# A change to a kernel

A Trainium2 kernel in raw Bass. Each change is traced through the code before it is run; then its result is given, and at the end why.

## The inputs

From the reference program:

~~~python
D_MODEL = 1024
BATCH = 1
SEQ = 256
DEPTH = 1
HEAD_DIM = 64
NSA_HEADS = D_MODEL // 128
NSA_KV_HEADS = 2
NSA_GROUP = NSA_HEADS // NSA_KV_HEADS
CMP_LEN = 32
CMP_STRIDE = 16
CMP_HIDDEN = 4 * HEAD_DIM
SLC_BLOCK = 64
SLC_TOPN = 16
WINDOW = 512
Q_BLOCK = 128
NSA_BRANCHES = 3
POOL_WINDOWS = (2, 4, 8, 16)
POOL_WIDTH = D_MODEL // 4
POOL_GROUP_DIM = POOL_WIDTH // 4
CONV_WIDTH = D_MODEL // 4
CONV_K = 3
N_BRANCHES = 3
NSA_Q_DIM = NSA_HEADS * HEAD_DIM
NSA_KV_DIM = 6 * NSA_KV_HEADS * HEAD_DIM
NSA_GATE_DIM = NSA_HEADS * NSA_BRANCHES
MERGE_GATE_DIM = N_BRANCHES * D_MODEL
IN_SIZES = (NSA_Q_DIM, NSA_KV_DIM, NSA_GATE_DIM, POOL_WIDTH, CONV_WIDTH, CONV_WIDTH, CONV_WIDTH, MERGE_GATE_DIM)
IN_DIM = NSA_Q_DIM + NSA_KV_DIM + NSA_GATE_DIM + POOL_WIDTH + 3 * CONV_WIDTH + MERGE_GATE_DIM
N_EXPERT_GROUPS = 4
EXPERTS_PER_GROUP = 8
N_EXPERTS = N_EXPERT_GROUPS * EXPERTS_PER_GROUP
EXPERT_TOP_K = 2
D_EXPERT = D_MODEL // 4
RMS_EPS = 1e-6
NEG_INF = -1e30
def setup_inputs(seed: int = 0) -> dict:
    key = jax.random.key(seed)
    ks = jax.random.split(key, 24)
    nrm = lambda k, shape, s: jax.random.normal(k, shape, jnp.float32) * s
    L, D = DEPTH, D_MODEL
    return {
        'x': nrm(ks[0], (BATCH, SEQ, D), 1.0),
        'norm1_g': 1.0 + nrm(ks[1], (L, D), 0.02),
        'w_in': nrm(ks[2], (L, D, IN_DIM), D ** -0.5),
        'cmp_pe': nrm(ks[3], (L, 2, CMP_LEN, HEAD_DIM), 0.1),
        'cmp_w1': nrm(ks[4], (L, 2, CMP_LEN * HEAD_DIM, CMP_HIDDEN), (CMP_LEN * HEAD_DIM) ** -0.5),
        'cmp_w2': nrm(ks[5], (L, 2, CMP_HIDDEN, HEAD_DIM), CMP_HIDDEN ** -0.5),
        'w_nsa_proj': nrm(ks[6], (L, NSA_Q_DIM, D), NSA_Q_DIM ** -0.5),
        'pool_w': nrm(ks[7], (L, len(POOL_WINDOWS), POOL_GROUP_DIM, POOL_GROUP_DIM), POOL_GROUP_DIM ** -0.5),
        'pool_scale': 1.0 + nrm(ks[8], (L, POOL_WIDTH), 0.02),
        'w_pool_proj': nrm(ks[9], (L, POOL_WIDTH, D), POOL_WIDTH ** -0.5),
        'conv_w': nrm(ks[10], (L, CONV_K, CONV_WIDTH), CONV_K ** -0.5),
        'w_conv_proj': nrm(ks[11], (L, CONV_WIDTH, D), CONV_WIDTH ** -0.5),
        'w_o': nrm(ks[12], (L, D, D), D ** -0.5),
        'norm2_g': 1.0 + nrm(ks[13], (L, D), 0.02),
        'router_group_w': nrm(ks[14], (L, D, N_EXPERT_GROUPS), D ** -0.5),
        'router_group_b': nrm(ks[15], (L, N_EXPERT_GROUPS), 0.01),
        'router_expert_w': nrm(ks[16], (L, D, N_EXPERTS), D ** -0.5),
        'router_expert_b': nrm(ks[17], (L, N_EXPERTS), 0.01),
        'expert_w1': nrm(ks[18], (L, N_EXPERTS, D, D_EXPERT), D ** -0.5),
        'expert_w3': nrm(ks[19], (L, N_EXPERTS, D, D_EXPERT), D ** -0.5),
        'expert_w2': nrm(ks[20], (L, N_EXPERTS, D_EXPERT, D), D_EXPERT ** -0.5),
        'final_norm_g': 1.0 + nrm(ks[21], (D,), 0.02),
    }
def setup_inputs(seed=0):
    import zlib
    import numpy as np
    out = dict(_drawn_inputs(seed))
    spreads = {}
    factors = {'pool_scale': 4.603,
     'router_group_b': 48.552,
     'router_expert_b': 28.335,
     'final_norm_g': 7.575,
     'cmp_pe': 5.253,
     'norm2_g': 3.387}
    for name, (base, spread) in spreads.items():
        noise = np.random.default_rng([zlib.crc32(name.encode()), seed]).standard_normal(out[name].shape)
        drawn = base * np.exp(spread * noise) if base else spread * noise
        out[name] = __import__('jax').numpy.asarray(drawn.astype(out[name].dtype))
    for name, factor in factors.items():
        out[name] = (out[name] * factor).astype(out[name].dtype)
    return out
~~~

## The kernel

This version passes the check below. Parts that the changes do not touch are left out, as marked.

~~~python
from contextlib import ExitStack
import concourse.bass as bass
from concourse import mybir
ALU = mybir.AluOpType
ACT = mybir.ActivationFunctionType
AX = mybir.AxisListType
F32 = mybir.dt.float32
F32R = mybir.dt.float32r
I32 = mybir.dt.int32
P = 128
D = 1024
T = 256
NT = T // P
KT = D // P
# ... lines 15 to 27 left out
HID = D // 4
HT = HID // P
QC = D // 4
NQT = D // QC
# ... lines 32 to 35 left out
NB = NE // EB
EPS = 1e-6
NEG = -1e30
SLOT = 2048
# ... lines 40 to 47 left out
N_CHUNKS = CH_WO + 2
VGC = 2 * P + GATES
HALF = D // 2
PROJ = 2 * HALF
# ... lines 52 to 61 left out
NQ = NQ1 + NQ2
ROUND = 4
NC = ROUND * NQ
ECHUNK = EB * 2 * HID
# ... lines 66 to 72 left out
PR_PS = PR_G1 + KT
PR_CW = PR_PS + 2
PR_PE = PR_CW + 2 * CONV_K
PR_G2 = PR_PE + CMP_LEN
PR_N = PR_G2 + KT
K_ID = 0
K_DIST = K_ID + P
K_CB = K_DIST + 3 * P
K_CM = K_CB + NT * HEADS * 16
K_IC = K_CM + NT * 16
K_TRI = K_IC + 2 * T
K_ONE = K_TRI + P
K_IOTA = K_ONE + P
K_SL = K_IOTA + CAP
K_RK = K_SL + HEADS
K_FOLD = K_RK + PER_GROUP
K_CAP = K_FOLD + 32
# ... lines 90 to 96 stand in the diff
            start[name] = (nc.sbuf_base + 31) // 32 * 32
            return ctx.enter_context(nc.sbuf_tensor(name, shape, dt))
        def over(name, shape, base, at=0):
            return nc.alloc_sbuf_tensor_at(name, shape, F32, offset=start[base] + 4 * at)
        def sem(name):
            return ctx.enter_context(nc.semaphore(name))
        bank = [ctx.enter_context(nc.psum_tensor(f"bank{i}", [P, 512], F32)) for i in range(8)]
        h = sb("h", [P, NT, D])
        con = sb("con", [P, K_N])
        prm = sb("prm", [P, PR_N])
        ring = sb("ring", [P, SLOTS, SLOT])
        stat = sb("stat", [P, 64])
        part = {s: over(f"part{s}", [P, SLOT], "ring", s * SLOT) for s in range(SET_A, SET_B + 4)}
        xs = over("xs", [P, NT, D], "ring", SLOT_PROJHI * SLOT)
        xhi = over("xhi", [P, KT, T], "ring", SLOT_XHI * SLOT)
        xlo = over("xlo", [P, KT, T], "ring", SLOT_XLO * SLOT)
        merged = over("merged", [P, NT, D], "ring", SLOT_MERGED * SLOT)
# ... lines 114 to 133 left out
        wg = sb("wg", [P, 2, P])
# ... lines 135 to 174 left out
        xn2 = att[:, 0:NT * D].rearrange("p (t d) -> p t d", t=NT)
        fin = xn2
        xgT = kv[:].rearrange("p (k s) -> p k s", k=KT)
        yN = over("yN", [P, D], "gab")[:]
# ... lines 179 to 185 left out
        lg, gap1, key1, first, left, gap2, key2, second_of, both = [
            qflat[:, 448 + NT * NE // 2 + 32 + i * NT * RC:448 + NT * NE // 2 + 32 + (i + 1) * NT * RC] if i < 6 else
            qflat[:, (i - 6) * NT * RC:(i - 5) * NT * RC] for i in range(9)]
# ... lines 189 to 196 left out
        g2b = con[:, K_DIST:K_DIST + D]
        fing = con[:, K_DIST:K_DIST + D]
        ident = con[:, K_ID:K_ID + P]
        dist = con[:, K_DIST:K_DIST + 3 * P]
        tri = con[:, K_TRI:K_TRI + P]
        ones = con[:, K_ONE:K_ONE + P]
        iota = con[:, K_IOTA:K_IOTA + CAP]
        cbias = con[:, K_CB:K_CB + NT * HEADS * 16].rearrange("p (a c) -> p a c", c=16)
        cmask = con[:, K_CM:K_CM + NT * 16].rearrange("p (t c) -> p t c", c=16)
        icnt = con[:, K_IC:K_IC + 2 * T].rearrange("p (a t) -> p a t", a=2)
        rk8 = con[:, K_RK:K_RK + PER_GROUP]
        fold = con[:, K_FOLD:K_FOLD + 32]
        fold2 = con[:, K_FOLD2:K_N]
        steps_of_cap = con[:, K_CAP:K_CAP + MAXPASS]
        x_in = [sem(f"x_in{t}") for t in range(NT)]
        ident_in = sem("ident_in")
        con_in = sem("con_in")
# ... lines 214 to 219 stand in the diff
        expert_in = [sem(f"expert_in{i}") for i in range(SLOTS // 2)]
        last_half_in = sem("last_half_in")
        last_in = sem("last_in")
        single_in = sem("single_in")
        expert_used = sem("expert_used")
        passes_done = sem("passes_done")
        out_done = sem("out_done")
        dve_step = sem("dve_step")
        zeros_set = sem("zeros_set")
        ssq_done = sem("ssq_done")
        rstd_done = sem("rstd_done")
        pool_step = sem("pool_step")
        warm_done = sem("warm_done")
        hi_done = sem("hi_done")
        split_done = sem("split_done")
        scaled = sem("scaled")
# ... lines 236 to 250 left out
        mix_full = sem("mix_full")
# ... lines 252 to 300 left out
        xn2_done = sem("xn2_done")
# ... lines 302 to 342 left out
        def per_row(ap):
            return ap.unsqueeze(2).to_broadcast([P, NT * ROWS, PER_GROUP])
        def flat(ap):
            n = len(ap.shape) - 1
            names = ["a", "b", "c", "d"][:n]
            return ap.rearrange(f"p {' '.join(names)} -> p ({' '.join(names)})") if n > 1 else ap
# ... lines 349 to 368 left out
        def have_high(act, n, half):
            landed(act, n, half)
            c = floats(n)
            nc.scalar.copy(high(n, half)[:, 0:c].bitcast(F32R), raw(n, half)[:, 0:c]).then_inc(hi_done, 1)
# ... lines 373 to 378 left out
        def columns(p):
            return slice(*PIECES[p])
# ... lines 381 to 389 left out
        def _(sp):
# ... lines 391 to 399 left out
            def front_chunk(n, half):
# ... lines 401 to 403 left out
                sp.dma_start(raw(n, half)[:, 0:c], front[n, half, :, 0:c]).then_inc(chunk_in[slot(n, half)], 16)
            def projections(i):
                if i >= 2:
                    sp.wait_ge(y_full, NT * (i - 1))
                sp.dma_start(proj(i), projs[i]).then_inc(proj_in[i % 2], 16)
            def single(c):
                return experts[c // NQ, c % NQ // 2, :, c % 2 * ECHUNK:(c % 2 + 1) * ECHUNK]
# ... lines 411 to 415 left out
            sp.dma_start(ident, consts[:, K_ID:K_ID + P]).then_inc(ident_in, 16)
            pieces = front.rearrange("n h p c -> n h (p c)")[CH_Q].rearrange("h (q p c) -> h q p c", q=2, p=P)
# ... lines 418 to 420 left out
            sp.dma_start(con[:, P:], consts[:, P:]).then_inc(con_in, 16)
# ... lines 422 to 480 left out
            for c in range(SLOTS + SINGLES, NC - 2, 2):
                sp.wait_ge(expert_used, earlier(c + 1) + 1)
                sp.dma_start(slots_of(c), experts[c // NQ, c % NQ // 2]).then_inc(expert_in[AT[c] // 2], 16)
            ends = experts.rearrange("(r b) q p c -> r b q (p c)", b=ROUND)[:, ROUND - 1, NQ // 2 - 1]
# ... lines 485 to 498 left out
            rounds = experts.rearrange("(r b) q p c -> r b q p c", b=ROUND)
# ... lines 500 to 508 left out
            for half, t in ((0, 0), (0, 1), (1, 0)):
                c = slice(half * HALF, (half + 1) * HALF)
# ... lines 511 to 514 left out
        def _(pool):
# ... lines 516 to 544 left out
            step(nc.gpsimd.tensor_tensor(rw[:], rw[:], prm[:, PR_G2:PR_G2 + KT].unsqueeze(2).to_broadcast([P, KT, HD]), ALU.mult))
            for n in range(2):
                pool.wait_ge((poolT_done, conv_done)[n], 1)
                step(nc.gpsimd.tensor_copy(mixhi[:, 512 * n:512 * n + 512].bitcast(F32R), flat(mixed[:, n])))
                nc.gpsimd.tensor_tensor(mixlo[:, 512 * n:512 * n + 512].bitcast(F32R), flat(mixed[:, n]), mixhi[:, 512 * n:512 * n + 512],
                                        ALU.subtract).then_inc(mix_split, 1)
            pool.wait_ge(vec_in, 16)
            for half in range(2):
                c = slice(half * HALF, (half + 1) * HALF)
                for t in range(NT):
                    pool.wait_ge(h_done, NT * half + t + 1)
                    nc.gpsimd.tensor_tensor(xn2[:, t, c], h[:, t, c], g2b[:, c], ALU.mult).then_inc(gained2, 1)
            half_means(4, 24, NT, rstd_done)
            pool.wait_ge(comb_in, 1)
            step(nc.gpsimd.tensor_tensor(of_tile(c1)[:, :, 1:ROWS], of_tile(weight)[:, :, 1:ROWS],
                                         first.rearrange("p (t c) -> p t c", t=NT)[:, :, 0:GROUPS], ALU.mult))
            step(nc.gpsimd.tensor_tensor(of_tile(c2)[:, :, 1:ROWS], of_tile(c1)[:, :, 1:ROWS], of_tile(e2)[:, :, 1:ROWS], ALU.mult))
            for t in range(NT):
                for share, c, oh in ((share1, c1, first), (share2, c2, second_of)):
                    ins = nc.gpsimd.tensor_tensor(share[:, t].rearrange("p (g e) -> p g e", g=GROUPS),
                                                  rows(oh)[:, t * ROWS + 1:(t + 1) * ROWS],
                                                  of_tile(c)[:, t, 1:ROWS].unsqueeze(2).to_broadcast([P, GROUPS, PER_GROUP]), ALU.mult)
            step(ins)
# ... lines 568 to 574 stand in the diff
            pool.wait_ge(means_done, 3)
            nc.gpsimd.tensor_tensor(stat[:, 30:32], stat[:, 28:30], stat[:, 32:34], ALU.pow).then_inc(rstd_last, 1)
        @block.scalar
        def _(act):
            for s1 in (hT_done, yn_done):
                act.sem_inc(s1, 1)
            act.dma_start(prm[:], params).then_inc(prm_in, 16)
            act.wait_ge(zeros_set, 9)
            nc.scalar.activation(squares[:, 0:2], stat[:, 32:34], ACT.Square).then_inc(warm_done, 1)
            act.wait_ge(warm_done, 1)
            for t in range(NT):
                act.wait_ge(x_in[t], 16)
                nc.scalar.activation(squares[:, t * D:(t + 1) * D], h[:, t], ACT.Square,
                                     scale=D ** -0.5, accum_out=stat[:, t:t + 1]).then_inc(ssq_done, 1)
            def q_high(half, pair):
                if pair < 2:
                    act.wait_ge(first_in[half], 16)
# ... lines 592 to 594 left out
                nc.scalar.copy(hi.bitcast(F32R), r).then_inc(hi_done, 1)
# ... lines 596 to 615 left out
            act.dma_start(flat(cw2[:]), small).then_inc(small_in, 16)
            act.dma_start(flat(wg[:]), wgrp).then_inc(small_in, 16)
            act.dma_start(flat(rw[:]), routerw).then_inc(small_in, 16)
            act.dma_start(rb[:], routerb.to_broadcast([P, RC])).then_inc(small_in, 16)
            have_high(act, CH_KV, 1)
            for half in range(2):
                have_high(act, CH_VG, half)
                act.wait_ge(q_full, half + 1)
                nc.scalar.mul(flat(qT[:, 2 * half:2 * half + 2]), bank[4 + half][:], HD ** -0.5).then_inc(q_done, 1)
            have_high(act, CH_UH, 0)
            act.wait_ge(kk_full, 1)
            nc.scalar.copy(flat(kT), bank[1][:]).then_inc(kk_done, 1)
            have_high(act, CH_UH, 1)
            act.wait_ge(vg_full, 1)
            for t in range(NT):
                nc.scalar.copy(vN[:, :, t], bank[2 + t][:, 0:2 * P].rearrange("p (b c) -> p b c", b=2))
# ... lines 632 to 634 left out
            for a in range(2):
                if a:
                    have_high(act, CH_BC, 1)
                    act.wait_ge(h_full, 1)
                    nc.scalar.copy(flat(convh), bank[1][:]).then_inc(ch_done, 1)
                act.wait_ge(hidp_full, 2 * a + 2)
                nc.scalar.copy(hidp[:, a], bank[6 + a][:, 0:2 * P]).then_inc(hidp_done, 1)
            have_high(act, CH_MG, 0)
            have_high(act, CH_MG, 1)
            def projection_high(i):
# ... lines 645 to 647 left out
                nc.scalar.copy(projhi[:, i % 2].bitcast(F32R), proj(i)).then_inc(projhi_done, 1)
# ... lines 649 to 658 left out
            def take_pT(n):
# ... lines 660 to 662 left out
                nc.scalar.copy(sPT[:, n % 2], bank[6][:, 0:3 * P]).then_inc(pT_done, 1)
# ... lines 664 to 667 left out
                elif n > 0:
                    act.wait_ge(merge_done, NT * (n - 1) + t + 1)
                else:
                    act.wait_ge(conv_done, 1)
                dst = gates[t + (NT if n == N_G - 1 else 0)]
                nc.scalar.activation(dst, bank[t][:], ACT.Tanh, scale=0.5).then_inc(g_done, 1)
            for i in range(N_LOOP):
                exps(4 * i)
                exps(4 * i + 1)
                have_high(act, CH_MG + i + 1, 0)
                take_pT(4 * i)
                have_high(act, CH_MG + i + 1, 1)
                gate_tanh(i, 0)
                take_pT(4 * i + 1)
                exps(4 * i + 2)
                exps(4 * i + 3)
# ... lines 684 to 689 stand in the diff
                    projection_high(i + 1)
                take_pT(4 * i + 3)
            have_high(act, CH_MG + 5, 0)
            act.wait_ge(scT_full, 1)
            nc.scalar.copy(scT[:, 0:T], bank[5][:, 0:T])
            nc.scalar.copy(scT[:, T:2 * T], bank[7][:, 0:T]).then_inc(scT_done, 1)
            have_high(act, CH_MG + 5, 1)
            act.wait_ge(csub_done, 1)
            nc.scalar.activation(pcx, pcx, ACT.Exp).then_inc(cexp_done, 1)
            gate_tanh(4, 0)
            gate_tanh(4, 1)
            have_high(act, CH_NSA, 0)
            act.wait_ge(pcT_full, 1)
            nc.scalar.copy(flat(pcT), bank[7][:]).then_inc(pcT_done, 1)
            have_high(act, CH_NSA, 1)
            for n in range(2):
                act.wait_ge(o_done, n + 1)
                nc.scalar.activation(flat(ohi[:, 2 * n:2 * n + 2]).bitcast(F32R), flat(oT[:, 2 * n:2 * n + 2]), ACT.Copy,
                                     scale=0.5).then_inc(ohi_done, 1)
            gate_tanh(5, 0)
# ... lines 710 to 716 stand in the diff
                               bank[(6, 4)[a] + t][:].rearrange("p (k q) -> p k q", q=P)).then_inc(mhi_done, 1)
            have_high(act, CH_WO, 1)
            merged_high(0, 0)
            merged_high(0, 1)
            have_high(act, CH_WO + 1, 0)
            have_high(act, CH_WO + 1, 1)
            merged_high(1, 0)
            merged_high(1, 1)
            def square(n):
                t, half = n % 2, n // 2
                act.wait_ge(h_done, n + 1)
                if n == 3:
                    act.wait_ge(ssq_done, NT + 1)
                scratch = (qflat[:, 0:512], qflat[:, 512:1024], vflat, qflat[:, 0:512])[n]
                nc.scalar.activation(scratch, h[:, t, half * 512:(half + 1) * 512], ACT.Square,
                                     scale=D ** -0.5, accum_out=stat[:, 4 + n:5 + n]).then_inc(ssq_done, 1)
            def h2T_part(n):
                act.wait_ge(h2T_full, n + 1)
                nc.scalar.copy(h2T[n], bank[4 + n][:]).then_inc(h2T_done[n // 2], 1)
            square(0)
            square(1)
            square(2)
            h2T_part(0)
            h2T_part(2)
            square(3)
            act.wait_ge(lgT_full, 1)
            nc.scalar.copy(lgT, bank[0][:, 0:T]).then_inc(lgT_done, 1)
            act.wait_ge(gained2, 2 * NT)
# ... lines 745 to 756 stand in the diff
            def hidden(after):
                act.wait_ge(hid1_full, after)
                nc.scalar.activation(sl1, bank[0][:, 0:HID], ACT.Silu).then_inc(silu_done, 1)
                act.wait_ge(hT_full, after)
                nc.scalar.copy(flat(hT), bank[1][:, 0:HT * P]).then_inc(hT_done, 1)
            def second_copy(after, p):
                act.wait_ge(ye_full, after * NP + (p + 1))
                act.wait_ge(cmb_done, after)
                nc.scalar.activation(yN[:, columns(p)].bitcast(F32R), second_out(p, slice(0, P)), ACT.Copy, scale=share).then_inc(yn_done, 1)
            act.wait_ge(xg_full, 1)
            nc.scalar.copy(flat(xgT[:, 0:2]), bank[4][:, 0:2 * P]).then_inc(xg0_done, 1)
            act.wait_ge(passes_done, 1)
            passes = act.value_load(npass[0:1, 0:1], min_val=1, max_val=MAXPASS)
            with act.Fori(0, passes * NB - 1) as b:
                hidden(b + 1)
                for p in range(NP):
# ... lines 773 to 775 left out
            def last_square(n, t):
                p, c, scratch = ((1, slice(0, 512), (kv[:, 512:1024], qflat[:, 0:512])), (2, columns(2), (sl1, hN)),
# ... lines 778 to 780 left out
                nc.scalar.activation(scratch[t], h[:, t, c], ACT.Square,
                                     scale=D ** -0.5, accum_out=stat[:, 12 + NT * n + t:13 + NT * n + t]).then_inc(ssq_done, 1)
# ... lines 783 to 796 left out
            for half in range(2):
                c = slice(half * 512, (half + 1) * 512)
                nc.scalar.activation(fin[:, 1, c], fin[:, 1, c], ACT.Copy, scale=stat[:, 31:32]).then_inc(act_fin, 1)
            act.wait_ge(act_fin, 2)
            act.dma_start(out[P:2 * P, HALF:D], fin[:, 1, HALF:D]).then_inc(out_done, 16)
        @block.vector
        def _(dve):
# ... lines 804 to 811 left out
            def scale_x(t, half):
                dve.wait_ge(rstd_done, t + 1)
                c = slice(half * HALF, (half + 1) * HALF)
# ... lines 815 to 854 left out
            for a in range(2):
                for g in range(KVG):
                    src = shf[:, a, g, 0:CMP_STRIDE * (NCMP + 1)].rearrange("p (c j z) -> p j c z", j=CMP_STRIDE // 2, z=2)
                    for hi in range(2):
                        ins = nc.vector.tensor_tensor(
                            fpe[:, a, 8 * hi:8 * hi + 8, g * NCMP:(g + 1) * NCMP],
                            src[:, :, hi:hi + NCMP, 0],
                            prm[:, PR_PE + 16 * a + 8 * hi:PR_PE + 16 * a + 8 * hi + 8].unsqueeze(2).to_broadcast([P, 8, NCMP]),
# ... lines 863 to 889 left out
            def scores(n):
# ... lines 891 to 895 left out
                step(nc.vector.scalar_tensor_tensor(sS[:, u % 2], dist, con[:, K_SL + i + g * REP:K_SL + i + g * REP + 1],
# ... lines 897 to 910 left out
            def merge(n, t):
                dve.wait_ge(g_done, NT * n + t + 1)
                dve.wait_ge(y_full, NT * n + t + 1)
                cols = slice(HALF, D) if n in (2, 3, 5) else slice(0, HALF)
# ... lines 915 to 925 left out
            def convolved():
# ... lines 927 to 938 left out
                nc.vector.scalar_tensor_tensor(flat(convT), flat(convT), 0.5, bank[2][:], ALU.mult, ALU.mult).then_inc(conv_done, 1)
            def mixed_pool():
                dve.wait_ge(mix_full, 1)
# ... lines 942 to 953 left out
            def gelu_product():
                dve.wait_ge(tanh_done, 1)
                for g in range(KVG):
                    c = slice(g * NCMP, (g + 1) * NCMP)
# ... lines 958 to 1003 left out
            nc.vector.tensor_tensor(pcx, pcx, pcs[:, 0].unsqueeze(2).to_broadcast([P, NT * HEADS, 16]),
# ... lines 1005 to 1011 left out
            step(nc.vector.tensor_tensor(pcx, pcx, pcs[:, 3].unsqueeze(2).to_broadcast([P, NT * HEADS, 16]), ALU.mult))
            for t in range(NT):
                a = slice(t * HEADS, (t + 1) * HEADS)
                ins = nc.vector.tensor_tensor(pc[:, a, 0:16], pcx[:, a], cmask[:, t].unsqueeze(1).to_broadcast([P, HEADS, 16]), ALU.mult)
            ins.then_inc(pc_done, 1)
            have_low(dve, CH_NSA, 0)
            for n in range(2):
                dve.wait_ge(oc_full, n + 1)
                o = flat(oT[:, 2 * n:2 * n + 2])
                nc.vector.tensor_tensor(o, o, bank[4 + n][:], ALU.add).then_inc(o_done, 1)
            for n in range(2):
                dve.wait_ge(ohi_done, n + 1)
                nc.vector.scalar_tensor_tensor(flat(olo[:, 2 * n:2 * n + 2]).bitcast(F32R), flat(oT[:, 2 * n:2 * n + 2]), 0.5,
                                               flat(ohi[:, 2 * n:2 * n + 2]), ALU.mult, ALU.subtract).then_inc(oT_done, 1)
# ... lines 1026 to 1058 left out
            rk = rk8.unsqueeze(1).to_broadcast([P, NT * ROWS, PER_GROUP])
# ... lines 1060 to 1075 left out
            nc.vector.tensor_tensor(mask.rearrange("p t (g e) -> p t g e", g=GROUPS),
                                    both.rearrange("p (t r e) -> p t r e", t=NT, r=ROWS)[:, :, 1:ROWS],
                                    first.rearrange("p (t c) -> p t c", t=NT)[:, :, 0:GROUPS].unsqueeze(3).to_broadcast([P, NT, GROUPS, PER_GROUP]),
# ... lines 1079 to 1083 left out
            step(nc.vector.tensor_tensor(of_tile(weight), of_tile(weight), total[:, 0:NT].unsqueeze(2).to_broadcast([P, NT, ROWS]), ALU.mult))
# ... lines 1085 to 1093 left out
            def select_tokens(of, bb):
                nc.vector.tensor_tensor(sel, iota.unsqueeze(1).unsqueeze(1).to_broadcast([P, NT, EB, CAP]),
                                        of[:, :, bass.ds(bb * EB, EB)].unsqueeze(3).to_broadcast([P, NT, EB, CAP]),
                                        ALU.is_equal).then_inc(sel_step, 1)
            def select_weights(b, bb):
                dve.wait_ge(sel_step, b + 1)
                dve.wait_ge(comb_ready, 1)
                nc.vector.tensor_tensor(selw, sel, comb[:, :, bass.ds(bb * EB, EB)].unsqueeze(3).to_broadcast([P, NT, EB, CAP]),
# ... lines 1102 to 1105 left out
            def gathered(b):
                dve.wait_ge(xg_full, b * 2 + 2 + 1)
                nc.vector.tensor_copy(flat(xgT[:, 4:8]), bank[3][:]).then_inc(xg1_done, 1)
# ... lines 1109 to 1111 left out
            def through(b):
                dve.wait_ge(silu_done, b + 1)
                nc.vector.tensor_tensor(hN, sl1, bank[0][:, HID:2 * HID], ALU.mult).then_inc(hn_done, 1)
                def low_part(p):
                    dve.wait_ge(yn_done, b * NP + (p + 1) + 1)
                    nc.vector.scalar_tensor_tensor(low_out(p).bitcast(F32R), second_out(p, slice(0, P)), share, yN[:, columns(p)],
# ... lines 1118 to 1128 left out
            select_tokens(ranks, 0)
            count_passes()
            step(nc.vector.tensor_copy(rank, ranks))
            dve.wait_ge(xg_full, 2)
            nc.vector.tensor_copy(flat(xgT[:, 2:4]), bank[5][:, 0:2 * P]).then_inc(xg1_done, 1)
            select_weights(0, 0)
            dve.wait_ge(passes_done, 1)
            passes = dve.value_load(npass[0:1, 0:1], min_val=1, max_val=MAXPASS)
            with dve.Fori(0, passes) as rnd:
                with dve.Fori(0, NB - 1) as bb:
                    b = rnd * NB + bb
                    gathered(b)
                    select(b + 1, bb + 1)
                    through(b)
                b = rnd * NB + (NB - 1)
                gathered(b)
                nc.vector.tensor_scalar(rank, rank, float(CAP), None, ALU.subtract).then_inc(rank_done, 1)
# ... lines 1146 to 1152 stand in the diff
            nc.vector.scalar_tensor_tensor(stat[:, 28:30], stat[:, 12:14], EPS, stat[:, 14:16], ALU.add, ALU.add).then_inc(means_done, 1)
            for n in (2, 3):
                dve.wait_ge(ssq_done, 3 * NT + (n + 1) * NT)
                dve.wait_ge(means_done, n - 1)
                nc.vector.tensor_tensor(stat[:, 28:30], stat[:, 28:30], stat[:, 12 + NT * n:14 + NT * n], ALU.add).then_inc(means_done, 1)
            dve.wait_ge(rstd_last, 1)
            for half in range(2):
                c = slice(half * 512, (half + 1) * 512)
                nc.vector.scalar_tensor_tensor(fin[:, 0, c], h[:, 0, c], stat[:, 30:31], fing[:, c], ALU.mult, ALU.mult).then_inc(dve_fin, 1)
        @block.tensor
# ... lines 1163 to 1171 stand in the diff
            for t in range(NT):
                for k in range(KT):
                    if k % 4 == 0:
                        pe.wait_ge(scaled, 2 * t + k // 4 + 1)
                    ins = nc.tensor.transpose(xT(k)[:, t * P:(t + 1) * P], xs[:, t, k * P:(k + 1) * P], ident)
                    if t == NT - 1:
                        ins.then_inc(xT_full, 1)
            def product(dst, whi, wlo, ahi, alo, start, stop):
                mm(dst, whi, ahi, start=start, stop=False)
                mm(dst, whi, alo, start=False, stop=False)
                return mm(dst, wlo, ahi, start=False, stop=stop)
            def parts(n, half, c):
                return [w[:, 0:floats(n)].bitcast(F32R).rearrange("p (k c) -> p k c", c=c) for w in (high(n, half), low(n, half))]
            def split(n, half):
                pe.wait_ge(split_done, splits(n, half))
            XH, XL = xhi[:].bitcast(F32R), xlo[:].bitcast(F32R)
            def channels(dst, w, c0, ks=range(KT), last=KT - 1, ahi=XH, alo=XL):
# ... lines 1189 to 1211 left out
            for t in range(NT):
                for k in range(KT):
                    w = parts(CH_VG, k // 4, VGC)
                    cols = slice(t * P, (t + 1) * P)
                    mm(bank[2 + t][:, 0:VGC], XH[:, k, cols], w[0][:, k % 4], start=(k == 0), stop=False)
                    mm(bank[2 + t][:, 0:VGC], XH[:, k, cols], w[1][:, k % 4], start=False, stop=False)
                    ins = mm(bank[2 + t][:, 0:VGC], XL[:, k, cols], w[0][:, k % 4], start=False, stop=(k == KT - 1))
            ins.then_inc(vg_full, 1)
            def compress(a):
                for half in range(2):
                    landed(pe, (CH_CK, CH_CV)[a], half)
                    w = raw((CH_CK, CH_CV)[a], half).rearrange("p (j c) -> p j c", j=8)
                    for j in range(8):
                        r = slice(32 * (j % 4), 32 * (j % 4) + 32)
                        ins = mm(bank[6 + a][r, 0:2 * P], fpe[:, a, 8 * half + j], w[:, j],
# ... lines 1227 to 1240 left out
            for a in range(2):
                for ht in range(2):
                    c = 32 * (2 * a + ht)
                    ins = mm(bank[7][:, c:c + 32], hidp[:, a, ht * P:(ht + 1) * P], fold, start=True, stop=True)
# ... lines 1245 to 1247 left out
            for a in range(2):
                ins = mm(bank[6][:, a * T:(a + 1) * T], wg[:, a], pooled[:, a], start=True, stop=True)
            ins.then_inc(mix_full, 1)
# ... lines 1251 to 1253 left out
            def s_unit(n):
                i, u = n // 4, n % 4
                g, b = u % 2, u // 2
                rows = slice(g * HD, (g + 1) * HD)
                if n >= 2:
                    pe.wait_ge(s_max, n - 1)
                for t in range(NT):
                    ins = mm(bank[4 + u % 2][:, t * P:(t + 1) * P + t * P], qT[rows, i, t * P:(t + 1) * P],
                             kT[rows, b, 0:(t + 1) * P], start=True, stop=True)
                ins.then_inc(s_full, 1)
            def t_unit(n):
# ... lines 1265 to 1269 left out
                for c in range(3):
                    ins = nc.tensor.transpose(bank[6][:, c * P:(c + 1) * P], sP[:, n % 2, c * P:(c + 1) * P], ident)
                ins.then_inc(pT_full, 1)
            def pv_units(i, b):
# ... lines 1274 to 1278 left out
                for kt in range(NT):
                    for g in range(KVG):
                        d = slice(g * HD, (g + 1) * HD)
                        q, p = (slice(0, T), slice(0, T)) if kt == 0 else (slice(P, T), slice(2 * P, 3 * P))
                        ins = mm(bank[7][d, q], vN[:, b, kt, d], sPT[:, g, p], start=(b == 0 and kt == 0), stop=(b == 1 and kt == 1))
                ins.then_inc(pv_full, 1)
            def gate(n, half, t):
# ... lines 1286 to 1288 left out
                whi, wlo = parts(CH_MG + n, half, HALF)
                cols = slice(t * P, (t + 1) * P)
                for k in range(4):
                    kk = 4 * half + k
                    mm(bank[t][:], XH[:, kk, cols], whi[:, k], start=(kk == 0), stop=False)
                    mm(bank[t][:], XH[:, kk, cols], wlo[:, k], start=False, stop=False)
                    ins = mm(bank[t][:], XL[:, kk, cols], whi[:, k], start=False, stop=(kk == KT - 1))
# ... lines 1296 to 1299 left out
            def mixed_part(n, t):
# ... lines 1301 to 1306 left out
                cols = slice(t * P, (t + 1) * P)
                for k in range(2):
                    mm(bank[2 + t][:], ahi[:, k, cols], whi[:, k], start=(k == 0), stop=False)
                    mm(bank[2 + t][:], ahi[:, k, cols], wlo[:, k], start=False, stop=False)
                    ins = mm(bank[2 + t][:], alo[:, k, cols], whi[:, k], start=False, stop=(k == 1))
# ... lines 1312 to 1331 left out
            for g in range(KVG):
                for ht in range(2):
                    mm(bank[4][g * HD:(g + 1) * HD, 0:16], cw2[:, ht], hidT[:, ht, g, 0:16], start=(ht == 0), stop=(ht == 1))
            for g in range(KVG):
                for r in range(REP):
                    for ht in range(2):
                        ins = mm(bank[4][32 * r:32 * r + 32, 64 + g * HD:64 + (g + 1) * HD], hidT[:, 2 + ht, g], cw2[:, 2 + ht],
# ... lines 1339 to 1343 left out
            for g in range(KVG):
                rows = slice(g * HD, (g + 1) * HD)
                for r in range(REP):
                    ins = mm(bank[(5, 7)[g]][32 * r:32 * r + 32, 0:T], kcT[rows], qT[rows, r], start=True, stop=True)
# ... lines 1348 to 1351 left out
            for t in range(NT):
                for g in range(KVG):
                    ins = nc.tensor.transpose(bank[6][:, (2 * t + g) * P:(2 * t + g + 1) * P], scT[:, g * T + t * P:g * T + (t + 1) * P], ident)
# ... lines 1355 to 1359 left out
            for t in range(NT):
                for g in range(KVG):
                    src = pc[:, t * HEADS + g * REP:t * HEADS + (g + 1) * REP].rearrange("p a c -> p (a c)")
                    ins = nc.tensor.transpose(bank[7][:, (2 * t + g) * P:(2 * t + g + 1) * P], src, ident)
# ... lines 1364 to 1366 left out
            for r in range(REP):
                for g in range(KVG):
                    ins = mm(bank[4 + r // 2][g * HD:(g + 1) * HD, (r % 2) * T:(r % 2 + 1) * T], vbd[:, g, r * HD:(r + 1) * HD],
# ... lines 1370 to 1375 left out
            def nsa(a, t):
# ... lines 1377 to 1379 left out
                whi, wlo = parts(CH_NSA, a, HALF)
                dst = bank[(2, 4)[a] + t][:]
                cols = slice(t * P, (t + 1) * P)
                OH, OL = ohi.bitcast(F32R), olo.bitcast(F32R)
                for r in range(REP):
                    mm(dst, OH[:, r, cols], whi[:, r], start=(r == 0), stop=False)
                    mm(dst, OH[:, r, cols], wlo[:, r], start=False, stop=False)
                    ins = mm(dst, OL[:, r, cols], whi[:, r], start=False, stop=(r == REP - 1))
                ins.then_inc(y_full, 1)
            def merged_turned(a):
                for t in range(NT):
                    pe.wait_ge(merge_done, NT * (N_LOOP + a) + t + 1)
                    for k in range(4):
                        c = (4 * a + k) * P
                        ins = nc.tensor.transpose(bank[(6, 4)[a] + t][:, k * P:(k + 1) * P], merged[:, t, c:c + P], ident)
                    ins.then_inc(tr_full, 1)
            def output(n, k):
                t, half = n % 2, n // 2
                whi, wlo = parts(CH_WO + k // 4, k // 2 % 2, D)
                cols, wc = slice(t * P, (t + 1) * P), slice(half * 512, (half + 1) * 512)
                MH, ML = mhi[:, k].bitcast(F32R), mlo[:, k].bitcast(F32R)
                mm(bank[n][:], MH[:, cols], whi[:, k % 2, wc], start=(k == 0), stop=False)
                mm(bank[n][:], MH[:, cols], wlo[:, k % 2, wc], start=False, stop=False)
                return mm(bank[n][:], ML[:, cols], whi[:, k % 2, wc], start=False, stop=(k == KT - 1))
# ... lines 1404 to 1417 left out
                if j < 3:
                    ins.then_inc(wo_used, 1)
                if j == 0:
                    merged_turned(1)
            for k in range(KT):
                pe.wait_ge(h_done, 2 + 2 * (k // 4))
                for t in range(NT):
                    ins = nc.tensor.transpose(bank[4 + k // 2][:, (k % 2) * T + t * P:(k % 2) * T + (t + 1) * P],
                                              h[:, t, k * P:(k + 1) * P], ident)
                if k % 2:
                    ins.then_inc(h2T_full, 1)
            pe.wait_ge(small_in, 64)
            for k in range(KT):
                pe.wait_ge(h2T_done[k // 4], 2)
                ins = mm(bank[0][HD * (k % 2):HD * (k % 2) + HD, 0:T], rw[:, k], h2T[k // 2][:, (k % 2) * T:(k % 2 + 1) * T], start=(k < 2), stop=(k >= KT - 2))
            ins.then_inc(lgT_full, 1)
            pe.wait_ge(lgT_done, 1)
# ... lines 1435 to 1441 stand in the diff
            for t in range(NT):
                ins = mm(bank[6][:, 0:NE], ones, mask[:, t], start=(t == 0), stop=(t == NT - 1))
            ins.then_inc(count_full, 1)
            def expert(j, q, e):
                return ring[:, AT[j * NQ + q], e * 512:(e + 1) * 512]
            def second_weights(j, p, ht, e):
                c0, c1 = PIECES[p]
                w = ring[:, AT[j * NQ + NQ1 + c0 // QC], HT * EB * (c0 % QC):HT * EB * (c0 % QC + c1 - c0)]
                return w.rearrange("p (a c) -> p a c", c=c1 - c0)[:, ht * EB + e]
            def have_expert(j, q):
                c = j * NQ + q
                if SLOTS <= c < SLOTS + SINGLES and c % 2 == 0:
                    pe.wait_ge(single_in, 16 * (SINGLES // 2))
                if c == NC - 1:
                    pe.wait_ge(last_in, bb * 16 + 16)
                else:
                    pe.wait_ge(expert_in[AT[c] // 2], bb * (16 * len(HELD[AT[c]])) + 16 * (turn(c) + 2))
            def gather(*ks):
                for k in ks:
                    for t in range(NT):
                        ins = mm(bank[2 + k // 4][:, (k % 4) * P:(k % 4 + 1) * P], xn2[:, t, k * P:(k + 1) * P],
                                 flat(sel[:, t]), start=(t == 0), stop=(t == NT - 1))
                    if k % 4 == 3:
                        ins.then_inc(xg_full, 1)
            pe.wait_ge(xn2_done, NT)
            pe.wait_ge(sel_step, 1)
            for k in range(4):
                for t in range(NT):
                    ins = mm(bank[4 + k // 2][:, (k % 2) * P:(k % 2 + 1) * P], xn2[:, t, k * P:(k + 1) * P],
                             flat(sel[:, t]), start=(t == 0), stop=(t == NT - 1))
# ... lines 1472 to 1475 left out
            with pe.Fori(0, passes * (NB // ROUND)) as bb:
                for j in range(ROUND):
                    b = bb * ROUND + j
                    pe.wait_ge(hn_done, b + 1)
                    for q in range(NQ1):
# ... lines 1481 to 1489 left out
                        for e in range(EB):
                            ins = mm(bank[0][CAP * e:CAP * (e + 1)], xgT[:, q, CAP * e:CAP * (e + 1)],
# ... lines 1492 to 1496 left out
                        if q == 2:
                            pe.wait_ge(sel_done, b + 1)
                            pe.wait_ge(hT_done, b + 1)
                            for t in range(NT):
                                ins = nc.tensor.transpose(bank[1][:, t * P:(t + 1) * P], flat(selw[:, t]), ident)
# ... lines 1502 to 1511 left out
                    for k in range(HT):
                        ins = nc.tensor.transpose(bank[1][:, k * P:(k + 1) * P], hN[:, k * P:(k + 1) * P], ident)
# ... lines 1514 to 1517 left out
                    def second(p):
# ... lines 1519 to 1522 left out
                        for ht in range(HT):
                            for e in range(EB):
                                ins = mm(second_out(p, slice(CAP * e, CAP * (e + 1))), hT[:, ht, CAP * e:CAP * (e + 1)],
                                         second_weights(j, p, ht, e), start=(ht == 0), stop=(ht == HT - 1))
                        ins.then_inc(ye_full, 1)
                    def combine(p):
# ... lines 1529 to 1531 left out
                        for t in range(NT):
                            pe.wait_ge(add_done, b * (NT * NP) + (NT * p + t + 6))
                            picked = cmbT[:, t * P:(t + 1) * P].bitcast(F32R)
                            mm(combined(p, t), picked, yN[:, columns(p)].bitcast(F32R), start=True, stop=False)
                            mm(combined(p, t), picked, low_out(p).bitcast(F32R), start=False, stop=True).then_inc(comb_done, 1)
# ... lines 1537 to 1551 left out
def constants():
    import numpy as np
    c = np.zeros((P, K_N), np.float32)
    q = np.arange(P)[:, None]
    far = np.float32(-1e34)
    c[:, K_ID:K_ID + P] = np.eye(P)
    key = np.arange(P)[None, :]
    c[:, K_DIST:K_DIST + P] = np.where(key <= q, key - q, far)
    key = np.arange(2 * P)[None, :]
    c[:, K_DIST + P:K_DIST + 3 * P] = np.where(key <= q + P, key - (q + P), far)
    c[:, K_TRI:K_TRI + P] = (q < np.arange(P)[None, :]) + TAKEN * np.eye(P)
    c[:, K_ONE:K_ONE + P] = 1.0
    c[:, K_IOTA:K_IOTA + CAP] = TAKEN + np.arange(CAP)
    slopes = 2.0 ** (-8.0 * np.arange(1, HEADS + 1) / HEADS)
    for t in range(NT):
        d = t * P + q - (np.arange(16)[None, :] * CMP_STRIDE + CMP_LEN - 1)
        ok = (d >= 0) & (np.arange(16)[None, :] < NCMP)
        c[:, K_CM + t * 16:K_CM + (t + 1) * 16] = ok
        for hd in range(HEADS):
            o = K_CB + (t * HEADS + hd) * 16
            c[:, o:o + 16] = np.where(ok, -slopes[hd] * d, far)
    tt = np.arange(T)
    for a in range(2):
        for g in range(2):
            c[g * HD:(g + 1) * HD, K_IC + a * T:K_IC + (a + 1) * T] = 1.0 / np.minimum(tt + 1, POOL_WINDOWS[2 * a + g])
    c[:, K_SL:K_SL + HEADS] = slopes
    c[:, K_FOLD:K_FOLD + 32] = q % 32 == np.arange(32)[None, :]
    c[:, K_CAP:K_CAP + MAXPASS] = CAP * np.arange(MAXPASS)
    c[:, K_FOLD2:K_N] = q % HD == np.arange(RC)[None, :]
    c[:, K_RK:K_RK + PER_GROUP] = PER_GROUP - np.arange(PER_GROUP)
    return c
def kernel(**inputs):
    import numpy as np
    import concourse.bacc as bacc
    from concourse.bass_utils import run_bass_kernel_spmd as run
    a = {k: np.asarray(v) for k, v in inputs.items()}
    def tiles(w):
        return w.reshape(-1, P, w.shape[1]).transpose(1, 0, 2).reshape(P, -1)
# ... lines 1590 to 1593 left out
    wq = w_in[:, 0:o_kv].reshape(D, KVG, REP, HD).transpose(0, 2, 1, 3).reshape(D, HEADS * HD)
    front = np.zeros((N_CHUNKS, 2, P, SLOT), np.float32)
    def put(n, w, by_columns=True):
        for half, part in enumerate(np.split(w, 2, axis=1 if by_columns else 0)):
            part = tiles(part)
            front[n, half, :, 0:part.shape[1]] = part
    def gate(i, c0, n):
        return w_in[:, o_m + i * D + c0:o_m + i * D + c0 + n]
    k_cmp, v_cmp, k_slc, v_slc, k_win, v_win = (w_in[:, o_kv + P * i:o_kv + P * (i + 1)] for i in range(6))
    put(CH_Q, wq)
    front[CH_Q] = front[CH_Q].reshape(2, P, 2, SLOT // 2).transpose(0, 2, 1, 3).reshape(2, P, SLOT)
    put(CH_KV, np.concatenate([k_cmp, v_cmp, k_slc, k_win], axis=1))
    put(CH_VG, np.concatenate([v_slc, v_win, w_in[:, o_gate:o_u]], axis=1), False)
# ... lines 1607 to 1610 left out
    for i, (m, c0) in enumerate(((1, 0), (2, 0), (1, HALF), (2, HALF), (0, 0), (0, HALF))):
        put(CH_MG + i, gate(m, c0, HALF), False)
    projs = np.stack([tiles(a[("w_pool_proj", "w_conv_proj")[i % 2]][0][:, HALF * (i // 2):HALF * (i // 2 + 1)])
                      for i in range(N_LOOP)])
    put(CH_NSA, a["w_nsa_proj"][0].reshape(KVG, REP, HD, D).transpose(1, 0, 2, 3).reshape(HEADS * HD, D))
    for i in range(2):
        put(CH_WO + i, a["w_o"][0][512 * i:512 * i + 512], False)
    params = np.concatenate([
        a["norm1_g"][0].reshape(KT, P), a["pool_scale"][0].reshape(2, P), a["conv_w"][0].reshape(2 * CONV_K, P),
        a["cmp_pe"][0].reshape(CMP_LEN, P), a["norm2_g"][0].reshape(KT, P)]).T
    wgrp = np.zeros((P, 2, P), np.float32)
    for g in range(4):
        o = (g % 2) * HD
        wgrp[o:o + HD, g // 2, o:o + HD] = a["pool_w"][0, g]
    w1 = a["expert_w1"][0].reshape(NB, EB, NQ1, P, HID)
    w3 = a["expert_w3"][0].reshape(NB, EB, NQ1, P, HID)
    w2 = a["expert_w2"][0].reshape(NB, EB, HT, P, NQT, QC)
    experts = np.concatenate([
        np.concatenate([w1, w3], axis=4).transpose(0, 2, 3, 1, 4).reshape(NB, NQ1, P, ECHUNK),
        w2.transpose(0, 4, 3, 2, 1, 5).reshape(NB, NQ2, P, ECHUNK)], axis=1)
    halves = experts[:, NQ - 1].reshape(NB, P, HT * EB, 2, QC // 2).transpose(0, 1, 3, 2, 4).copy()
    experts[:, NQ - 1] = halves.reshape(NB, P, ECHUNK)
    ends = np.stack([experts[:, NQ - 2], halves.transpose(0, 2, 1, 3, 4).reshape(NB, P, ECHUNK)], axis=1).reshape(NB, P, 2 * ECHUNK)
    experts = experts.reshape(NB, NQ // 2, 2, P, ECHUNK).transpose(0, 1, 3, 2, 4).reshape(NB, NQ // 2, P, 2 * ECHUNK)
    experts[ROUND - 1::ROUND, NQ // 2 - 1] = ends[ROUND - 1::ROUND]
    arrays = {
        "x": a["x"][0],
        "params": params,
        "consts": constants(),
        "front": front,
# ... lines 1641 to 1647 stand in the diff
        "experts": experts,
    }
    nc = bacc.Bacc("TRN2", target_bir_lowering=False, num_devices=1, dynamic_dma_scratch_size=256)
    args, feed = [], {}
    for name, v in arrays.items():
        feed[f"in_{name}"] = np.ascontiguousarray(v)
        args.append(nc.dram_tensor(f"in_{name}", v.shape, F32, kind="ExternalInput").ap())
    args.append(nc.dram_tensor("out_y", (T, D), F32, kind="ExternalOutput").ap())
    build(nc, *args)
    r = run(nc, [feed], core_ids=[0])
    return r.results[0]["out_y"].reshape(1, T, D)
~~~

## The check

Each version is built for the chip and then run in the instruction-level simulator with its race detector on. The run must end, and the outputs must be finite and agree with the reference within bounds. A version can fail by a data race, a semaphore race, a deadlock, NaN or inf, wrong values, a read of memory that it has not written, or a refusal by the build. The simulator fills memory that was never written with NaN and refuses most reads of bytes that still belong to an earlier tile.

## Change 1, to the kernel above

~~~diff
--- before.py
+++ after.py
@@ -90,7 +90,7 @@
 K_FOLD2 = K_CAP + MAXPASS
 K_N = K_FOLD2 + RC
 TAKEN = 1024.0
-def build(nc, x, params, consts, front, projs, small, wgrp, vecs, routerw, routerb, experts, out):
+def build(nc, x, params, consts, front, projs, small, wgrp, gain2, lastrows, routerw, routerb, experts, out):
     with ExitStack() as ctx:
         start = {}
         def sb(name, shape, dt=F32):
@@ -214,6 +214,9 @@
         prm_in = sem("prm_in")
         small_in = sem("small_in")
         vec_in = sem("vec_in")
+        last_rows_in = sem("last_rows_in")
+        fing_full = sem("fing_full")
+        fing_done = sem("fing_done")
         first_in = [sem(f"first_in{half}") for half in range(2)]
         chunk_in = {s: sem(f"chunk_in{s}") for s in (0, 1, 2, 3, *range(SET_A, SET_B + 4, 2))}
         proj_in = [sem(f"proj_in{i}") for i in range(2)]
@@ -568,7 +571,7 @@
             nc.gpsimd.tensor_tensor(flat(comb), flat(share1), flat(share2), ALU.add).then_inc(comb_ready, 1)
             pool.wait_ge(passes_done, 1)
             passes = pool.value_load(npass[0:1, 0:1], min_val=1, max_val=MAXPASS)
-            pool.wait_ge(vec_in, 32)
+            pool.wait_ge(fing_done, 2)
             for p, c in ((1, slice(0, 512)), (2, columns(2)), (3, columns(3))):
                 pool.wait_ge(add_done, passes * (NT * NP * NB) + (NT * p + 1 - NT))
                 nc.gpsimd.tensor_tensor(fin[:, 1, c], h[:, 1, c], fing[:, c], ALU.mult).then_inc(gained_most, 1)
@@ -684,6 +687,8 @@
                 gate_tanh(i, 1)
                 take_pT(4 * i + 2)
                 if i == 1:
+                    act.wait_ge(mix_full, 1)
+                    act.dma_start(flat(wg[:]), lastrows).then_inc(last_rows_in, 16)
                     act.wait_ge(gelu_in, 1)
                     nc.scalar.activation(hidu[:], hidu[:], ACT.Tanh, scale=GELU_C).then_inc(tanh_done, 1)
                 if i + 1 < N_LOOP:
@@ -710,7 +715,7 @@
             have_high(act, CH_WO, 0)
             gate_tanh(5, 1)
             act.wait_ge(oT_done, 2)
-            act.dma_start(g2b, vecs[0:1].to_broadcast([P, D])).then_inc(vec_in, 16)
+            act.dma_start(g2b, gain2.to_broadcast([P, D])).then_inc(vec_in, 16)
             def merged_high(a, t):
                 act.wait_ge(tr_full, NT * a + t + 1)
                 nc.scalar.copy(mhi[:, 4 * a:4 * a + 4, t * P:(t + 1) * P].bitcast(F32R),
@@ -745,12 +750,13 @@
             act.wait_ge(rstd_done, NT + 1)
             for t in range(NT):
                 nc.scalar.activation(xn2[:, t], xn2[:, t], ACT.Copy, scale=stat[:, 26 + t:27 + t]).then_inc(xn2_done, 1)
-            act.wait_ge(xn2_done, NT)
-            act.dma_start(fing, vecs[1:2].to_broadcast([P, D])).then_inc(vec_in, 16)
             act.wait_ge(sub_done, 1)
             nc.scalar.activation(gexp, gap1.rearrange("p (t c) -> p t c", t=NT)[:, :, 0:PER_GROUP], ACT.Exp).then_inc(exp_done, 1)
             act.wait_ge(sub_done, 2)
             nc.scalar.activation(e2, behind, ACT.Exp).then_inc(exp_done, 1)
+            act.wait_ge(fing_full, 1)
+            for half in range(2):
+                nc.scalar.copy(fing[:, half * HALF:(half + 1) * HALF], bank[(7, 2)[half]][:]).then_inc(fing_done, 1)
             def gathered_copy(b):
                 act.wait_ge(xg_full, b * 2 + 2)
                 nc.scalar.copy(flat(xgT[:, 0:4]), bank[2][:]).then_inc(xg0_done, 1)
@@ -1146,7 +1152,7 @@
                 dve.wait_ge(rank_done, rnd + 1)
                 select(b + 1, 0)
                 through(b)
-            dve.wait_ge(vec_in, 32)
+            dve.wait_ge(fing_done, 2)
             dve.wait_ge(add_done, passes * (NT * NP * NB) + 7)
             nc.vector.tensor_tensor(fin[:, 1, columns(4)], h[:, 1, columns(4)], fing[:, columns(4)], ALU.mult).then_inc(gained, 1)
             dve.wait_ge(ssq_done, 3 * NT + 2 * NT)
@@ -1163,9 +1169,9 @@
         def _(pe):
             mm = nc.tensor.matmul
             pe.sem_inc(ye_full, NP)
-            def keep_busy(n, stationary, moving):
+            def keep_busy(n, stationary, moving, out=bank[7]):
                 for _ in range(n):
-                    mm(bank[7][:, 0:2 * P], stationary, moving, start=True, stop=True)
+                    mm(out[:, 0:2 * P], stationary, moving, start=True, stop=True)
             pe.wait_ge(zeros_set, 9)
             keep_busy(5, pcw[:, 0, 0:P], pcw[:, 0, 0:2 * P])
             pe.wait_ge(ident_in, 16)
@@ -1435,7 +1441,12 @@
             for t in range(NT):
                 ins = mm(bank[3][:, t * RC:(t + 1) * RC], lgT[:, t * P:(t + 1) * P], fold2, start=True, stop=True)
             ins.then_inc(logit_full, 1)
-            keep_busy(8, ident, con[:, K_TRI:K_TRI + 2 * P])
+            pe.wait_ge(last_rows_in, 16)
+            for c in range(4):
+                row = ident[:, c:c + 1].to_broadcast([P, P])
+                ins = mm(bank[(7, 2)[c // 2]][:, (c % 2) * 256:(c % 2 + 1) * 256], row, flat(wg[:]), start=True, stop=True)
+            ins.then_inc(fing_full, 1)
+            keep_busy(5, ident, con[:, K_TRI:K_TRI + 2 * P], bank[6])
             pe.wait_ge(mask_done, 1)
             mm(bank[1][:, 0:NT * NE], tri, flat(mask), start=True, stop=False)
             mm(bank[1][:, NE:2 * NE], ones, mask[:, 0], start=False, stop=True).then_inc(rank_full, 1)
@@ -1641,7 +1652,8 @@
         "projs": projs,
         "small": tiles(a["cmp_w2"][0].reshape(2 * HID, HD)),
         "wgrp": wgrp.reshape(P, 2 * P),
-        "vecs": np.stack([a["norm2_g"][0], a["final_norm_g"]]),
+        "gain2": a["norm2_g"],
+        "lastrows": np.tile(a["final_norm_g"].reshape(4, 256), (32, 1)),
         "routerw": tiles(np.concatenate([np.pad(a["router_group_w"][0], ((0, 0), (0, PER_GROUP - GROUPS))), a["router_expert_w"][0],
                                             np.zeros((D, HD - RC), np.float32)], axis=1)),
         "routerb": np.concatenate([a["router_group_b"][0], np.full(PER_GROUP - GROUPS, NEG, np.float32), a["router_expert_b"][0]])[None],
~~~

### Trace

1. Hunks in order.
 - `build` signature: `vecs` becomes `gain2, lastrows`.
 - New semaphores `last_rows_in`, `fing_full`, `fing_done`.
 - Pool: `vec_in` 32 becomes `fing_done` 2 before the reads of `fing`.
 - Scalar, loop trip i == 1: wait `mix_full`, DMA `lastrows` into `wg`.
 - Scalar: the `g2b` DMA takes `gain2`.
 - Scalar: the `fing` DMA and its `xn2_done` wait go; two copies from banks 7 and 2 into `fing` arrive after the second Exp.
 - Vector: `vec_in` 32 becomes `fing_done` 2.
 - Tensor: `keep_busy` gains `out`; four matmuls write banks 7 and 2; a `keep_busy` of 5 goes to bank 6.
 - Host: `gain2` and `lastrows` arrays.

2. Host arrays. The dict order is x, params, consts, front, projs, small, wgrp, gain2, lastrows, routerw, routerb, experts, then out, which is the order of the signature. `gain2` has shape (1, 1024), as `vecs[0:1]` had. `final_norm_g.reshape(4, 256)` tiled 32 times gives [128, 256], matching `flat(wg[:])`, whose free size is 2·128 = 256. Partition c, for c = 0..3, holds g[256c : 256c+256].

3. Values of the broadcast. The stationary operand is `ident[:, c:c + 1].to_broadcast([P, P])`, so lhsT[k, m] = 1 when k = c and 0 otherwise. By the Trainium skill's tensor engine page a matmul computes lhsT.T @ rhs, so out[m, n] = wg[c, n] for every m. Trip c = 0 writes bank 7 columns 0:256 with g[0:256]; c = 1 writes bank 7 columns 256:512; c = 2 and c = 3 fill bank 2 with g[512:1024]. The copies send bank 7 to `fing[:, 0:512]` and bank 2 to `fing[:, 512:1024]`, which is the right order. All 128 rows of `wg` are finite after the DMA, so zero times a row gives no NaN. One product is with 1.0 and the others are 0, in F32, so no material precision loss is expected.

4. Does the second `start=True` in a bank destroy the first half? The PSUM page says `first_mm` clears the bits of the bank, not the data, and nothing accumulates onto columns 0:256 afterwards. The first half survives.

5. Operand legality. The output is 256 columns of F32 in one bank, within 512. Both inputs are in SBUF, with the partition taken from dim 0 and a later step of 0 in the stationary operand. The skill states no ban on a zero step for a stationary F32 operand; its column-step limits concern FWL, which is not for FP32. Whether the builder has its own objection is not printed, so a small doubt stays.

6. The overwrite of `wg`. The old contents come from `act.dma_start(flat(wg[:]), wgrp)` and are read by `mm(bank[6]..., wg[:, a], pooled[:, a], ...)`, whose last instruction increments `mix_full`. Matmuls complete in program order, so `mix_full` 1 covers both reads. Scalar waits for it and only then issues the new DMA. Other printed uses of `wg`: none. Whether an overlay lies on `wg` is in left-out lines; no printed line shows one.

7. Can the `mix_full` wait block? On the tensor queue the mix matmuls stand before the attention helpers. Scalar has by then passed `take_pT(6)`, which takes probabilities transposed by `t_unit`, defined after the mix group. The wait is very likely met already, and no dependence of the mix on this later Scalar point is visible.

8. The read of the new `wg`. `pe.wait_ge(last_rows_in, 16)` needs the only DMA on that semaphore, at its full count, so all data has landed. The DMA was issued at i == 1, far before the router. `small_in` is still 64 from its own four DMAs and is not disturbed.

9. Bank 7 before the new matmuls. Its last contents are the `h` transposes for k = 6, 7. The loop over `rw` waits `pe.wait_ge(h2T_done[k // 4], 2)`; for k = 4..7 this is `h2T_done[1]` ≥ 2, both copies of banks 6 and 7. So bank 7 is drained, and bank 6 too, which admits the new `keep_busy`.

10. Bank 2 before the new matmuls. It held `output(2, k)`, read for the residual of h. The transposes of h wait `h_done` ≥ 4 when k = 4, that is all four pieces. Bank 2 is free. Logits are in bank 3 and `lgT` came from bank 0, so readers there touch other banks.

11. Banks while Scalar copies. After `fing_full` the tensor engine writes bank 6 (busy, then count), bank 1 (rank), and banks 4 and 5 (first gather). `gather` puts k = 4..7 in bank 3. Can a later `gather` of k = 0..3 hit bank 2 while Scalar still reads it? Scalar's bank 2 copy comes before `nc.scalar.copy(flat(xgT[:, 0:2]), bank[4][:, 0:2 * P]).then_inc(xg0_done, 1)` in its queue. Scalar is strict FIFO by the PSUM page, and the first expert matmul reads `xgT` at q = 0, so it depends on that copy; its wait is in left-out lines 1481-1489. The same chain protects bank 7 from `second_out` or `combined`. The exact banks of these helpers are not printed.

12. `keep_busy` in bank 6 against the count. The five writes precede `mm(bank[6][:, 0:NE], ones, mask[:, t], start=(t == 0), ...)` on the same queue with start at t = 0. The count is not polluted. Its moving operand is `con` 1312:1568, tri and ones.

13. The overwrite of `g2b` by `fing`. Both are `con` 128:1152 (K_DIST = 128; K_TRI = 128+384+256+32+512 = 1312). Pool's reads of `g2b` increment `gained2`, and Scalar waited for 2·NT = 4 before the `xn2` scaling, so every read has ended; Pool itself had waited `vec_in` 16, so the first DMA had landed. The dropped `xn2_done` wait guarded nothing that the copies need: they touch neither `xn2` nor the `stat` columns. `ident`, columns 0:128, is outside the write.

14. Consumers of `fing`. Two copies each increment `fing_done`; Pool and Vector wait for 2 before their first read. Vector's last loop with `fing` follows its wait in queue order. `vec_in` now totals 16 and no printed wait asks for 32.

15. Cycle check. Scalar waits `sub_done` 1 and 2 before `fing_full`; those come from the logits, matmuls issued before the fing group. The tensor engine's fing group waits only on `last_rows_in`. After it, `mask_done` comes from Vector after the logits, without the Exps, and Scalar issues those before waiting on `fing_full`. No edge returns, so no deadlock appears.

16. Weighing. No fault is found. The riskiest new access is Scalar's read of bank 2 against the loop's gather into it; it is closed by the FIFO order before `xg0_done`, with its tensor-side wait unseen. Lesser residues are an unseen overlay on `wg` and the zero-step stationary operand. The forecast is that the version passes.

Verdict before the run: it passes the check (chance of passing: 87 in 100).

### Result

The version passed the check. It also gave the right result on a Trainium2 chip.

## Why change 1 passed

A near version failed with a data race:

~~~text
PsumBankConflict: PSUM bank conflict (core 0): PE WRITE(bank7) and the earlier PE WRITE(bank7) both use PSUM bank 7, partitions 0-31, and nothing orders them: the earlier instruction is PE instruction #1170 and engine PE is only synchronized with PE instructions through #1167. PSUM collision: two Tensor Engine matmuls from different row tiles (stationary operands at SBUF partitions 0 and 32, tiling mode 32x128) write the same PSUM bank quadrant (partitions 0-127 and 0-127) without ordering. The PE array runs different row tiles of one tiling mode concurrently; on trn2 this is NRT error 1004 (PSUM_COLLISION) at 4 or more fp32 columns per matmul and silently wrong sums at 1-2 columns.
[cut]
~~~

From that version to this one:

~~~diff
--- before.py
+++ after.py
@@ -1444,6 +1444,6 @@
             pe.wait_ge(last_rows_in, 16)
             for c in range(4):
-                row = slice(32 * c, 32 * c + 1)
-                ins = mm(bank[(7, 2)[c // 2]][:, (c % 2) * 256:(c % 2 + 1) * 256], ones[row], flat(wg[:])[row], start=True, stop=True)
+                row = ident[:, c:c + 1].to_broadcast([P, P])
+                ins = mm(bank[(7, 2)[c // 2]][:, (c % 2) * 256:(c % 2 + 1) * 256], row, flat(wg[:]), start=True, stop=True)
             ins.then_inc(fing_full, 1)
             keep_busy(5, ident, con[:, K_TRI:K_TRI + 2 * P], bank[6])
@@ -1654,5 +1654,5 @@
         "wgrp": wgrp.reshape(P, 2 * P),
         "gain2": a["norm2_g"],
-        "lastrows": np.repeat(a["final_norm_g"].reshape(4, 256), 32, axis=0),
+        "lastrows": np.tile(a["final_norm_g"].reshape(4, 256), (32, 1)),
         "routerw": tiles(np.concatenate([np.pad(a["router_group_w"][0], ((0, 0), (0, PER_GROUP - GROUPS))), a["router_expert_w"][0],
                                             np.zeros((D, HD - RC), np.float32)], axis=1)),
~~~

The new group sends two matmuls into each of banks 7 and 2: c = 0, 1 and c = 2, 3. No semaphore stands between them. It could most easily have broken there. The line that keeps it right is `row = ident[:, c:c + 1].to_broadcast([P, P])` with `flat(wg[:])` whole: every operand spans all 128 partitions from partition 0, so all four matmuls use the same full-height row tile and no two different row tiles meet.

The near version used `row = slice(32 * c, 32 * c + 1)`, one partition at 0, 32, 64 or 96. The message reports stationary operands at partitions 0 and 32 in bank 7, which are likely c = 0 and c = 1. Bank 2 had the same shape with 64 and 96; the printed part of the message, which is cut, does not name it.

The rule comes from the message and the Trainium skill's PSUM page: matmuls of different row tiles of one tiling mode may run at once, and must not write one bank quadrant unordered, even in disjoint columns. Queue order does not suffice.

The one-hot column now selects row c, so `np.tile` has to put the four quarters in rows 0 to 3; with `np.repeat`, rows 0 to 3 would all hold the first quarter (not run).

The trace in hindsight. Steps 3 and 5 come nearest to the deciding fact: full 128-row operands, partition from dim 0. Neither asks whether two matmuls into one bank use different row tiles. Step 4 treats the shared bank only through the accumulation bits, so the main risk was avoided without being named.

The pass settles step 5's doubt about the zero-step stationary operand for the build, and the separate chip run gave the right result with it. Step 11 rests partly on left-out waits before the first expert matmul, and step 6 leaves a possible overlay on `wg` unseen. Step 7's order is only "very likely" from printed lines. The pass showed no race or deadlock there, without showing which line orders them.

To carry over. When a change puts several small-K matmuls into one PSUM bank quadrant, compare the start partitions of their stationary operands: different row tiles of one tiling mode need ordering or separate banks or quadrants, even for disjoint columns. A full-height one-hot stationary operand avoids the case.
